# A change to a kernel

A Trainium2 kernel in raw Bass. Each change is traced through the code before it is run; then its result is given, and at the end why.

## The inputs

From the reference program:

~~~python
D_MODEL = 1024
BATCH = 1
SEQ = 512
DEPTH = 1
CHUNK = 64
MIX_WIDTH = D_MODEL
LRU_WIDTH = MIX_WIDTH // 2
ATT_WIDTH = MIX_WIDTH - LRU_WIDTH
LRU_BLOCKS = 8
LRU_BLOCK_W = LRU_WIDTH // LRU_BLOCKS
CONV_W = 4
LRU_C = 8.0
ATT_HEADS = 8
ATT_HEAD_DIM = ATT_WIDTH // ATT_HEADS
Q_BLOCK = 128
D_FF = -(-8 * D_MODEL // (3 * 256)) * 256
IN_COLS = 2 * LRU_WIDTH + 3 * ATT_WIDTH
EPS = 1e-6
GRID_W = 64
HEAD_DIM = 64
NA_HEADS = 8
NA_KH_MAX = 8
NA_KW = 16
NA_QBLK = 16
NA_BAND = 2 * NA_KW
NA_W = NA_HEADS * HEAD_DIM
GQA_HEADS = 8
GQA_KV_HEADS = 2
GQA_QBLK = 128
ROPE_THETA = 10000.0
GQA_Q_W = GQA_HEADS * HEAD_DIM
GQA_KV_W = GQA_KV_HEADS * HEAD_DIM
MEM_TOKENS = 256
MEM_HEADS = 4
MEM_HEAD_DIM = 128
MEM_W = MEM_HEADS * MEM_HEAD_DIM
N_BRANCH = 3
BRANCH_WIDTH = 512
GATE_W = N_BRANCH * D_MODEL
IN_W = 3 * NA_W + GQA_Q_W + 2 * GQA_KV_W + MEM_W + GATE_W
N_EXPERTS = 16
EC_CAPACITY_FACTOR = 2
D_FF_EXPERT = 1024
LN_EPS = 1e-5
RMS_EPS = 1e-6
NEG_INF = -1e30
def setup_inputs(seed=0):
    out = dict(first_inputs(seed))
    for name, value in second_inputs(seed + 1).items():
        if name != "x":
            out[name + "_2"] = value
    return out
def setup_inputs(seed=0):
    import zlib
    import numpy as np
    out = dict(_drawn_inputs(seed))
    spreads = {}
    factors = {'b_rg': 8.0,
     'b_ig': 8.0,
     'b_gate_2': 8.0,
     'na_rpb_2': 28.167,
     'gqa_q_gain_2': 8.0,
     'gqa_k_gain_2': 8.0,
     'ln2_b_2': 2.751}
    for name, (base, spread) in spreads.items():
        noise = np.random.default_rng([zlib.crc32(name.encode()), seed]).standard_normal(out[name].shape)
        drawn = base * np.exp(spread * noise) if base else spread * noise
        out[name] = __import__('jax').numpy.asarray(drawn.astype(out[name].dtype))
    for name, factor in factors.items():
        out[name] = (out[name] * factor).astype(out[name].dtype)
    return out
~~~

## The kernel

This version passes the check below. Parts that the changes do not touch are left out, as marked.

~~~python
from contextlib import ExitStack
import numpy as np
import concourse.bass as bass
from concourse import mybir
P = 128
S = 512
D = 1024
KT = D // P
TT = S // P
UC = 256
DFF = 2816
E = 16
CAP = 64
DFE = 1024
M = 256
QE = 4
RS = 13
# ... lines 18 to 21 left out
ALPHA = 2.0 ** 0.25
# ... lines 23 to 28 left out
AX = mybir.AxisListType.X
# ... lines 30 to 37 left out
    def __init__(self, kind, counts, after=None, kw=None, dst=None, src=None,
                 u=None, w=None, c0=0, K=KT, mode=None, evac=None, nt=S, row0=0, who=(), r0=0,
                 dh=None, dl=None, nf=0, T=TT, k0=0, cols=UC, scale=None, perm=False, f32=False, const=1.0, n0=0,
                 d=0, grow=None, rows=None,
                 att=None, h=0, half=0, n=0, hs=(), qt=(), nkt=(), a=None):
        self.kind, self.counts, self.after, self.kw, self.dst, self.src = kind, counts, after, kw, dst, src
        self.u, self.w, self.c0, self.K, self.mode, self.evac = u, w, c0, K, mode, evac
        self.nt, self.row0, self.who, self.r0 = nt, row0, who, r0
        self.dh, self.dl, self.nf, self.T, self.scale = dh, dl, nf, T, scale
        self.perm, self.f32, self.const, self.n0 = perm, f32, const, n0
        self.d, self.grow, self.rows = d, grow, rows
        self.k0, self.cols = k0, cols
# ... lines 50 to 53 left out
    at = {}
    for st in plan:
        st.at = dict(at)
# ... lines 57 to 60 left out
def build(nc, x, w_in, w_out, w_ffn_in, w_ffn_out, mem, w_in2, w_memkv, w_branch, w_out2, w_router,
# ... lines 62 to 64 left out
    def at(name, kb, shape, dt=F32):
        return nc.alloc_sbuf_tensor_at(name, shape, dt, offset=base + int(kb * 1024), align_bytes=32)
    def sem(name):
        return ctx.enter_context(nc.semaphore(name))
# ... lines 69 to 99 left out
    RAW = at("RAW", R0, [P, 2, KT * UC])
    RING = [at(f"RING{i}", kb, [P, 2048]) for i, kb in enumerate((*(R0 + 8 * i for i in range(8)), 181.5, 189.5, 197.5, 56, 16))]
    ONCE = {n: [at(f"ONCE{n}{h}", kb, [P, 1024]) for h, kb in enumerate(kbs)]
# ... lines 103 to 119 left out
    LNC = at("LNC", 180.9375, [P, 2, KT])
    GT = [at(f"GT{i}", kb, [P, 2, 2, S]) for i, kb in enumerate((72, 88, R0 + 40))]
    MG = at("MG", R0 + 48, [P, KT, S])
    X = at("X", 160.5, [P, TT, D])
# ... lines 124 to 127 left out
    ST = at("ST", 181, [P, 128])
# ... lines 129 to 138 left out
    SLOT = at("SLOT", 0.5625, [P, TT, E])
    CHO = at("CHO", 1, [P, 2, TT, E], F32R)
    CSUM = at("CSUM", 1.5, [P, 2, TT, E])
# ... lines 142 to 145 left out
    OHT = at("OHT", 4, [P, TT, QE * CAP], F32R)
    XS = [at(f"XS{i}", kb, [P, KT, QE, CAP]) for i, kb in enumerate((8, 48))]
    SS = at("SS", 24, [P, 2, S], F32R)
    HT = at("HT", 28, [P, 2, KT, P])
    SG = at("SG", 36, [P, DFE])
    YHM = at("YHM", 40, [P, D], F32R)
    YLM = at("YLM", 44, [P, D], F32R)
    Y7 = at("Y7", 48, [P, D])
    IOTA = at("IOTA", 205.5, [P, S])
    GCOL = at("GCOL", 180.8125, [P, E // 2])
    ICOL = at("ICOL", 180.875, [P, E // 2])
# ... lines 157 to 163 stand in the diff
    ROW7 = at("ROW7", 36, [P, D])
    AF = at("AF", 12, [32, 256])
    VAL = at("VAL", 14, [32, CAP])
    VSW = at("VSW", 14.25, [32, CAP])
    VMX = at("VMX", 14.5, [32, CAP])
    WR = at("WR", 34.25, [P, KT, 32])
    LGT = at("LGT", 15.5, [P, TT, E])
    X2H = at("X2H", 64, [P, TT, D], F32R)
    X2L = at("X2L", 80, [P, TT, D], F32R)
    ps = [ctx.enter_context(nc.psum_tensor(f"bank{i}", [P, 512], F32)) for i in range(8)]
    LIN, SB, TR, PV = ps[0:3], ps[3:5], ps[5:7], ps[7]
    TXB = [TR[0], TR[1], SB[0], SB[1]]
    ident = CST[:, C_ID:C_ID + P]
    ROWS = CST[0:16, C_LT:C_LT + 256]
    wr_rows = CST[:, C_NEG:C_NEG + KT * E].rearrange("p (k e) -> p k e", e=E)
    TX8 = [TR[0], TR[1], SB[0], SB[1], LIN[1], LIN[2], LIN[0], TR[0]]
# ... lines 180 to 182 left out
    raw_in = [sem(f"raw_in{i}") for i in range(2)]
    names = """w_hi w_lo res evA evD act_hi act_lo tx_ps tx_hi tx_lo ms sd rc nrm conv gmm sig ysm w0_hi w0_lo
               lexp lgl lt lm2 lsq lin lrec ysq yhi ylo grown qk mx e_ab p tr ptA ptD pv o rope rxn rope_p
               ms_hi ms_lo saved band0 band1 x2h x2l lgp lgs afp af top ixp rtok cols colg rcp pn ohi t1A t1D wrp xt_ps xtA xtD lgc lg2 sq ass rat lrs asq arc fms fsd fnr ftn""".split()
    names.extend(["rms_q", "rsd_q"])
    s = {n: sem(n) for n in names}
    x_in = [sem(f"x_in{t}") for t in range(TT)]
    consts_in, vec_in, mem_in, rows_in, b48_in, xre_in, out_in, bd_in, bd0, moe_in = (
        sem(n) for n in "consts_in vec_in mem_in rows_in b48_in xre_in out_in bd_in bd0 moe_in".split())
    xd = nc.dram_tensor("x_saved", (S, D), F32, kind="Internal").ap().rearrange("(t p) d -> p t d", p=P)
    win_rpb = nc.dram_tensor("win_rpb", (16, 120, 48), F32, kind="Internal").ap()
    win_in = sem("win_in")
    rows2_in = sem("rows2_in")
    wr_in = sem("wr_in")
    lnc_in = sem("lnc_in")
    gfin_in = sem("gfin_in")
    late_in = sem("late_in")
    def wait(e, name, values, less=0):
# ... lines 201 to 211 left out
    def unit(w, c0, K, mode, evac, dst=None, src="x", nt=S, row0=0, k0=0, split=0, **kw):
# ... lines 213 to 243 left out
    def in_parts(*args, parts, **kw):
        made = []
        def part(i):
# ... lines 247 to 254 left out
    def tx(src, dh, dl, nf, T, scale=None, perm=False, f32=False, const=1.0, **kw):
# ... lines 256 to 259 left out
    def rms(src, dst, d, grow=None, **kw):
# ... lines 261 to 309 left out
    rms(X, XN, D, ready=x_in)
    tx(XN, XH, XL, KT, TT, scale=V_GMIX, feeds="x", by_token=True)
# ... lines 312 to 351 left out
    def halves(part):
# ... lines 353 to 365 left out
    rms(X, XN, D, after=plan[-1])
    memv(0)()
    tx(XN, XH, XL, KT, TT, scale=V_GFFN, feeds="x")
# ... lines 369 to 439 left out
    tx(GQT, QG, None, 4, TT, f32=True, const=0.125, loose=True)
# ... lines 441 to 493 left out
    class Chain:
        def __init__(self, e, name):
            self.e, self.s, self.n = e, sem(name), 0
        def link(self, ins):
            ins.then_inc(self.s, 1)
            self.n += 1
            self.e.wait_ge(self.s, self.n)
# ... lines 501 to 506 left out
    def pieces(a, b):
        bank = TR[b][:, :].rearrange("p (k q) -> p k q", k=2)
# ... lines 509 to 545 left out
    def features(a):
# ... lines 547 to 553 left out
        if a.att == "gqa":
            q = slice(a.half * P, a.half * P + P)
            return PV[:, 0:P], hi[:, a.h, q], lo[:, a.h, q]
        hi, lo = (v[:, a.h, :].rearrange("p (r b c) -> p b c r", r=8, b=4)[:, a.half] for v in (hi, lo))
        return PV[:, 0:P].rearrange("p (c r) -> p c r", c=16), hi, lo
# ... lines 559 to 562 left out
    def rotate(engine, link, t, two, i, factors, op):
        xn = rope_views()[0]
        for n, col in enumerate(factors):
# ... lines 566 to 571 left out
        return engine.tensor_tensor(kk[:, :, i::2], two[:, 0, 8:10], two[:, 1, 8:10], op)
    QUADS = E // QE
    ring_in = [sem(f"ring_in{i}") for i in range(RS)]
    once_in = {n: sem(f"once_in{n}") for n in ONCE}
    used_half = sem("used_half")
    row1_ps, spread1, row_ps, spread, resid, whole = (sem(n) for n in "row1_ps spread1 row_ps spread resid whole".split())
    (used, oht, ssr, gth, xsc, su, hm, tp, hc, yh, yl, sct, acc) = (
        sem(n) for n in "used oht ssr gth xsc su hm tp hc yh yl sct acc".split())
    GU = [LIN[0], LIN[1], LIN[2], PV]
    YB = [[LIN[2], PV] if g % 2 else SB for g in range(E // 2 - 2)] + [[LIN[2], PV], LIN[0:2]]
    ZB = [SB, TR]
    gu_v = w_gu[0].rearrange("e (k p) f -> p (e k) f", p=P)
    dn_v = w_down[0].rearrange("e (i p k) d -> p (e i) (k d)", k=2, p=P)
    todo = [(kind, 2 * q + i) for q in range(QUADS) for kind in "GD" for i in range(2)]
    order = [(kind, g, c) for kind, g in todo for c in range(16 if kind == "G" else 8)]
    chunks = len(order)
    done_at = {(kind, g): n + 1 for n, (kind, g, c) in enumerate(order)}
    ringed = [n for n in range(chunks) if n not in ONCE]
# ... lines 590 to 603 stand in the diff
            if kind == "G":
                return gu_v[:, 8 * (2 * g + c % 2) + c // 2, :]
            return dn_v[:, (2 * g + c % 2) * 4 + c // 2, :]
        def load(n):
            src, r = source(n), ring_place(n)
            if r is not None:
                sp.dma_start(RING[r % RS][:, :], src).then_inc(ring_in[r % RS], 16)
                return
            for h in range(2):
                if n == AFTER_LOGITS and h:
                    sp.wait_ge(s["lg2"], 1)
                sp.dma_start(ONCE[n][h][:, :], src[:, 1024 * h:1024 * h + 1024]).then_inc(once_in[n], 16)
        wait(sp, "pv", total)
        for r in (2, 3, 4, 8, 9, 10):
            load(ringed[r])
        wait(sp, "ms_hi", total)
        wait(sp, "ms_lo", total)
        for r in (5, 6, 7):
            load(ringed[r])
        wait(sp, "w_lo", total)
        for r in (0, 1):
            load(ringed[r])
        wait(sp, "res", total)
        for n in (*ringed[RS - 2:RS], 15, 34, 38, AFTER_LOGITS):
            load(n)
        sp.wait_ge(s["x2l"], TT)
        sp.wait_ge(s["xt_ps"], KT)
        for n in IN_X:
            load(n)
        def slot_free(n):
            sp.wait_ge(used, ringed[ring_place(n) - RS] + 1)
        for n in range(0, HALVED, 2):
            for h in range(2):
                sp.wait_ge(*((used, n + 2) if h else (used_half, n // 2 + 1)))
                for r in (RS + n, RS + n + 1):
                    src, c = source(ringed[r]), slice(1024 * h, 1024 * h + 1024)
                    sp.dma_start(RING[r % RS][:, c], src[:, c]).then_inc(ring_in[r % RS], 16)
# ... lines 641 to 654 stand in the diff
        sp.wait_ge(out_in, 16 * TT)
        sp.wait_ge(rows_out, 32)
    def experts_pool(pool, link):
        pool.wait_ge(gth, KT)
        pool.dma_start(ROWS[:, :], rows[1:5].rearrange("i (k c) -> (i k) c", c=256)).then_inc(rows2_in, 16)
        pool.wait_ge(gth, KT * QUADS)
        for t in range(TT):
            link(nc.gpsimd.tensor_tensor(RES[:, t, :], X2H[:, t, :].bitcast(F32), X2L[:, t, :].bitcast(F32),
# ... lines 663 to 669 left out
        for t in range(TT):
            pool.wait_ge(s["x2h"], TT + t + 1)
            nc.gpsimd.tensor_tensor(X2L[:, t, :], X[:, t, :], X2H[:, t, :].bitcast(F32),
                                    ALU.subtract).then_inc(s["x2l"], 1)
        pool.wait_ge(spread, 4)
        for t in range(TT):
            pool.wait_ge(s["ftn"], t + 1)
            nc.gpsimd.tensor_tensor(X[:, t, :], X[:, t, :], LN2R[:, 1, :], ALU.add).then_inc(s["fnr"], 1)
        pool.wait_ge(s["ftn"], TT + 1)
        nc.gpsimd.tensor_tensor(ROW6[:, :], ROW6[:, :], LN2R[:, 1, :], ALU.add).then_inc(s["fnr"], 1)
        def chosen_rows(row, j):
            pool.indirect_dma_start(out[0], bass.IndirectOffsetOnAxis(ap=IDX[:, j:j + 1], axis=0), row[:, :], None,
                                    bounds_check=S - 1, oob_is_err=False).then_inc(rows_out, 16)
        pool.wait_ge(dup, 1)
        pool.wait_ge(s["fnr"], TT + 1)
# ... lines 685 to 691 stand in the diff
        act.preload_act_table_set("exp_and_others")
        wait(act, "pv", total)
        act.dma_start(IOTA[:, :], consts[:, C_IOTA:C_IOTA + S]).then_inc(moe_in, 16)
        act.wait_ge(lnc_in, 32)
        for k in range(0, KT, 2):
            act.wait_ge(s["xt_ps"], k + 1)
            A(X2T[:, k, :], TX8[k][:, :], ACT.Identity, scale=LNC[:, 0, k:k + 1],
              bias=LNC[:, 1, k:k + 1]).then_inc(s["xtA"], 1)
        act.wait_ge(s["lgp"], 1)
        A(LGP[:, :], PV[:, :], ACT.Copy).then_inc(s["lgc"], 1)
        act.wait_ge(s["lgs"], 1)
        A(LGT[:, :, :], LGT[:, :, :], ACT.Exp).then_inc(s["afp"], 1)
        for t in range(EARLY, TT):
# ... lines 705 to 708 left out
            A(X2H[:, t, :], X[:, t, :], ACT.Copy).then_inc(s["x2h"], 1)
        act.wait_ge(s["af"], 1)
        A(RTOK[:, :, 1:1 + E], LGT[:, :, :], ACT.Copy).then_inc(s["rtok"], 1)
        for c in (0, 33):
            A(RTOK[:, :, c:c + 1], CST[:, C_TC:C_TC + TT].unsqueeze(2), ACT.Copy).then_inc(s["rtok"], 1)
        A(LTR[:, :], CST[:, C_LT:C_LT + P], ACT.Identity, scale=-1.0,
          bias=CST[:, C_ONE:C_ONE + 1]).then_inc(s["rtok"], 1)
        A(ONR[:, :], ones, ACT.Copy).then_inc(s["rtok"], 1)
        def outputs(g):
# ... lines 718 to 728 stand in the diff
              scale=ALPHA).then_inc(spread1, 1)
        def rows_spread(q):
            act.wait_ge(row_ps, q + 1)
            A(LN2R[:, q // 2, 512 * (q % 2):512 * (q % 2) + 512], TR[1][:, :], ACT.Copy).then_inc(spread, 1)
        def root(n):
            act.wait_ge(s["fms"], n + 1)
            A(ST[:, S_STD[n]:S_STD[n] + 1], ST[:, S_MEAN[n] + 1:S_MEAN[n] + 2], ACT.Sqrt,
              bias=CST[:, C_EPS5:C_EPS5 + 1]).then_inc(s["fsd"], 1)
        def scaled(n):
            act.wait_ge(fct, n + 1)
            rows = X[:, n, :] if n < TT else ROW6[:, :]
            A(rows, rows, ACT.Copy, scale=ST[:, S_REC[n]:S_REC[n] + 1]).then_inc(s["ftn"], 1)
        def tokens(p, batches):
            for d in (2 * j + i for j in batches for i in range(2)):
                act.wait_ge(gth, KT * p + d + 1)
                bank = SB[d % 2][:, 0:QE * CAP]
                A(XS[p % 2][:, d, :, :], bank.rearrange("p (e c) -> p e c", e=QE), ACT.Identity,
                  scale=LNC[:, 0, d:d + 1], bias=LNC[:, 1, d:d + 1]).then_inc(xsc, 1)
# ... lines 747 to 752 left out
        def hidden(g):
            for i in range(2):
                act.wait_ge(tp, 2 * g + i + 1)
                bank = (LIN if g == LAST else TR)[i]
                A(HT[:, g % 2, 4 * i:4 * i + 4, :], bank[:, :].rearrange("p (f s) -> p f s", s=P),
                  ACT.Copy).then_inc(hc, 1)
        tokens(0, range(4))
        for kind, g in todo:
            if kind == "D":
# ... lines 762 to 766 left out
                if g < LAST:
                    act.wait_ge(used, done_at["D", g])
# ... lines 769 to 777 left out
            if g == LAST - 1:
                for t in range(TT):
                    act.wait_ge(whole, t + 1)
                    A(X2H[:, t, :], X[:, t, :], ACT.Copy).then_inc(s["x2h"], 1)
# ... lines 782 to 798 left out
    def experts_dve(dve, chain):
        V, link = nc.vector, chain.link
# ... lines 801 to 824 left out
        V.tensor_reduce(THR[:, :], VMX[:, :], AX, ALU.min).then_inc(s["top"], 1)
# ... lines 826 to 843 left out
        def slot_columns(p):
            dve.wait_ge(s["cols"], p + 1)
# ... lines 846 to 857 left out
        def outputs(g):
            for h in range(2):
                dve.wait_ge(yh, 2 * g + h + 1)
                c = slice(512 * h, 512 * h + 512)
                V.scalar_tensor_tensor(YLM[:, c], YB[g][h][:, :], GCOL[:, g:g + 1],
                                       YHM[:, c].bitcast(F32), ALU.mult, ALU.subtract).then_inc(yl, 1)
        def accumulate(g, k):
            dve.wait_ge(sct, 8 * g + k + 1)
            xs = X[:, k // 2, 512 * (k % 2):512 * (k % 2) + 512]
            if g == 0:
                V.tensor_copy(xs, TR[k % 2][:, :]).then_inc(acc, 1)
            else:
                V.tensor_tensor(xs, TR[k % 2][:, :], xs, ALU.add).then_inc(acc, 1)
# ... lines 871 to 875 left out
        def slots_of(g):
            V.tensor_scalar(SS[:, g % 2, :], IOTA[:, :], ICOL[:, g:g + 1], None, ALU.is_equal).then_inc(ssr, 1)
        def same_tokens():
            dve.wait_ge(ids, 1)
            V.memset(TWICE[:, :], 0.0)
            for j in range(2):
# ... lines 882 to 899 stand in the diff
        def deviation(n):
            dve.wait_ge(s["fsd"], n + 1)
            return V.reciprocal(ST[:, S_REC[n]:S_REC[n] + 1], ST[:, S_STD[n]:S_STD[n] + 1])
        def token_moments(t):
            moments(t, [X[:, t, 512 * h:512 * h + 512] for h in range(2)])
        def token_centred(t):
            link(centred(t, X[:, t, :], X[:, t, :], LN2R[:, 0, :]))
            deviation(t).then_inc(fct, 1)
        for idx, (kind, x) in enumerate(todo):
            if kind == "G":
# ... lines 910 to 919 left out
                if x == LAST:
                    dve.wait_ge(spread, 4)
                    dve.wait_ge(s["x2h"], 2 * TT)
                    dve.wait_ge(s["x2l"], 2 * TT)
# ... lines 924 to 931 left out
            elif x < LAST:
# ... lines 933 to 941 left out
                if x == LAST - 1:
                    dve.wait_ge(fsc, 1)
                    moments(TT, [SB[h][:, :] for h in range(2)])
                    for h in range(2):
                        c = slice(512 * h, 512 * h + 512)
                        ins = centred(TT, ROW6[:, c], SB[h][:, :], LN2R[:, 0, c])
                    link(ins)
# ... lines 949 to 955 stand in the diff
        link(ins)
        link(deviation(TT + 1))
        for h in range(2):
            c = slice(512 * h, 512 * h + 512)
            V.scalar_tensor_tensor(ROW7[:, c], ROW7[:, c], ST[:, S_REC[TT + 1]:S_REC[TT + 1] + 1], LN2R[:, 1, c],
                                   ALU.mult, ALU.add).then_inc(row7, 1)
    def experts_pe(pe):
        T = nc.tensor
        for name in ("o", "p", "ptA", "ptD", "tx_hi", "tx_lo"):
# ... lines 965 to 1000 left out
        pe.wait_ge(s["x2h"], 1)
# ... lines 1002 to 1004 left out
        T.transpose(LIN[1][:, 0:E], THR[0:E, :].to_broadcast([E, P]), ident[0:E, 0:E]).then_inc(s["ixp"], 1)
# ... lines 1006 to 1019 left out
        pe.wait_ge(s["x2l"], TT)
        def gather(p, d):
            if d == 0:
                pe.wait_ge(oht, 2 * p + 1)
                if p:
                    pe.wait_ge(yl, max(2, 2 * (2 * p - 2)))
# ... lines 1026 to 1034 left out
        def columns(p, scattered):
            if scattered:
                pe.wait_ge(acc, scattered)
            for j in range(2):
                for t in range(TT):
                    ins = T.matmul(TR[1][:, 34 * j:34 * j + 34], OHT[:, t, P * j:P * j + P], RTOK[:, t, :],
                                   start=t == 0, stop=t == TT - 1)
            ins.then_inc(s["cols"], 1)
        def scatter(g, k):
            t, c = slice(k // 2 * P, k // 2 * P + P), slice(512 * (k % 2), 512 * (k % 2) + 512)
            if k == 0:
                pe.wait_ge(yh, 2 * g + 2)
                pe.wait_ge(yl, 2 * g + 2)
# ... lines 1048 to 1051 left out
                pe.wait_ge(acc, 8 * g + k - 1)
            T.matmul(TR[k % 2][:, :], SS[:, g % 2, t], YHM[:, c], start=True, stop=False)
            T.matmul(TR[k % 2][:, :], SS[:, g % 2, t], YLM[:, c], start=False, stop=True).then_inc(sct, 1)
        def slot_ids():
            pe.wait_ge(s["colg"], QUADS)
            pe.wait_ge(xsc, KT * QUADS)
            pe.wait_ge(yl, 2 * (LAST - 2))
            for j in range(2):
                ins = T.transpose(SB[0][:, P * j:P * j + P], ICOL[:, LAST - 1 + j:LAST + j].to_broadcast([P, P]), ident)
            ins.then_inc(ids, 1)
        def own_rows(j, h):
            if j == 0 and h == 0:
                pe.wait_ge(dup, 1)
                pe.wait_ge(s["x2h"], 2 * TT)
                pe.wait_ge(s["x2l"], 2 * TT)
            if j and h:
                pe.wait_ge(spread, 4)
            c = slice(512 * h, 512 * h + 512)
            for t in range(TT):
                T.matmul(ZB[j][h][:, :], OHT[:, t, P * j:P * j + P], X2H[:, t, c], start=t == 0, stop=False)
                T.matmul(ZB[j][h][:, :], OHT[:, t, P * j:P * j + P], X2L[:, t, c], start=False, stop=False)
        def same_rows(j):
            for h in range(2):
                c = slice(512 * h, 512 * h + 512)
                T.matmul(ZB[j][h][:, :], DUP[:, j, :], YHM[:, c], start=False, stop=False)
                ins = T.matmul(ZB[j][h][:, :], DUP[:, j, :], YLM[:, c], start=False, stop=j == 0)
            if j == 0:
                ins.then_inc(fsc, 1)
        def hidden(g, scattered):
            pe.wait_ge(hm, 2 * g + 2)
            if scattered:
                pe.wait_ge(acc, scattered)
            banks = LIN if g == LAST else TR
            for f in range(KT):
                c = slice(f // 2 * 2 * P + f % 2, f // 2 * 2 * P + 2 * P, 2)
                ins = T.transpose(banks[f // 4][:, f % 4 * P:f % 4 * P + P], SG[:, c], ident)
                if f % 4 == 3:
                    ins.then_inc(tp, 1)
        def spread_row(bank, first, landed):
            for h in range(2):
                r = first + h
                ins = T.matmul(bank[:, 256 * h:256 * h + 256], ident[0:16, r:r + 1].to_broadcast([16, P]), ROWS[:, :],
                               start=True, stop=True)
            ins.then_inc(landed, 1)
        def landed(n):
            r = ring_place(n)
            if r is None:
                pe.wait_ge(once_in[n], 32)
            elif n < chunks - 2:
                pe.wait_ge(ring_in[r % RS], 16 * (r // RS + 1 + (r >= RS and r % RS < HALVED)))
        def gate_up(g, c, n):
# ... lines 1103 to 1105 left out
            for b in range(4):
                if c == 1 and g:
# ... lines 1108 to 1111 left out
                    else:
                        pe.wait_ge(hm, 2 * g + b - 3)
                        if g % 2 == 0:
                            pe.wait_ge(yl, 2 * g + b - 3)
                T.matmul(GU[b][0:CAP, :], XS[p % 2][:, k, e, :], weight(n - 1, 512 * b), start=k == 0, stop=k == KT - 1)
                ins = T.matmul(GU[b][CAP:P, :], XS[p % 2][:, k, e + 1, :], weight(n, 512 * b),
# ... lines 1118 to 1121 left out
        def down(g, c, n):
            r = c // 2
            if r == 0:
                pe.wait_ge(hc, 2 * g + 2)
                if g == LAST - 1:
                    pe.wait_ge(hm, 2 * LAST + 2)
                elif g % 2:
                    pe.wait_ge(hm, 2 * g + 2)
                elif g:
# ... lines 1131 to 1144 stand in the diff
                ins.then_inc(used, 2)
        for d in range(2):
            gather(0, d)
        scattered = 0
        for n, (kind, x, c) in enumerate(order):
            if c == 0:
# ... lines 1151 to 1154 left out
            if (kind, x) == ("D", 1) and c == 6:
# ... lines 1156 to 1163 left out
            if c % 2:
# ... lines 1165 to 1170 left out
                if kind == "D" and x % 2 == 0 and 0 < x < LAST - 1 and c == 7:
                    pe.wait_ge(hc, 2 * x + 4)
                    columns(x // 2 + 1, 8 * scattered)
                if (kind, x) == ("D", LAST - 3) and c in (1, 5):
                    for h in range(2):
                        if c == 1:
                            pe.wait_ge(rows2_in, 16)
                            pe.wait_ge(su, 2 * LAST - 2)
                        else:
                            pe.wait_ge(spread1, h + 1)
                        spread_row(LIN[h], 4 * (c // 4) + 2 * h, row1_ps)
                if (kind, x) == ("G", LAST - 1) and c == 9:
                    slot_ids()
                if (kind, x) == ("G", LAST - 1) and c == 15:
                    own_rows(0, 0)
                if (kind, x) == ("G", LAST) and c == 1:
                    own_rows(0, 1)
                if (kind, x) == ("G", LAST) and c in (13, 15):
                    own_rows(1, c // 2 - 6)
                if (kind, x) == ("G", LAST) and 4 < c < 12:
                    q = c // 2 - 2
                    if q:
                        pe.wait_ge(spread, q)
                    else:
                        pe.wait_ge(acc, 8 * scattered)
                        pe.wait_ge(hc, 2 * LAST)
                    spread_row(TR[1], 8 + 2 * q, row_ps)
                if prev and prev[0] == "D" and prev[1] < LAST - 1 and c < 7:
                    if c == 1:
                        pe.wait_ge(hc, 4 * (prev[1] // 2 + 1))
                    for k in ((0, 1, 2), (3, 4, 5), (6, 7))[c // 2]:
                        scatter(prev[1], k)
                    scattered = prev[1] + 1
                if (kind, x) == ("D", LAST) and c == 1:
                    pe.wait_ge(yh, 2 * LAST)
# ... lines 1206 to 1214 stand in the diff
    def _(sp):
        for t in range(TT):
            sp.dma_start(X[:, t, :], xv[t]).then_inc(x_in[t], 16)
        for st in plan:
            if st.kind == "unit":
                u, K = st.u, st.K
                if u >= 2:
                    sp.wait_ge(s["w_lo"], u - 1)
                if u == 1:
                    sp.wait_ge(raw_in[0], 32)
                dst = RAW[:, u % 2, :K * st.cols].rearrange("p (k c) -> p k c", c=st.cols)
                if st.evac == "ffn":
                    for g in range(2):
                        src = st.w[:, g * DFF + st.c0:g * DFF + st.c0 + P].rearrange("(k p) c -> p k c", p=P)
                        sp.dma_start(dst[:, :, g * P:g * P + P], src).then_inc(raw_in[u % 2], 16)
                else:
                    src = st.w[st.row0:st.row0 + K * P, st.c0:st.c0 + st.cols].rearrange("(k p) c -> p k c", p=P)
                    for h in range(2):
                        kk = slice(h * K // 2, (h + 1) * K // 2)
                        sp.dma_start(dst[:, kk, :], src[:, kk, :]).then_inc(raw_in[u % 2], 16)
                if u == 1:
                    sp.dma_start(MEMT[:, :, :], mem[0].rearrange("(t p) d -> p t d", p=P)).then_inc(mem_in, 16)
                    for a, b in ((C_LT, C_ONE), (C_COS, C_N1)):
                        sp.dma_start(CST[:, a:b], consts[:, a:b]).then_inc(late_in, 16)
# ... lines 1239 to 1241 left out
    def _(pool):
# ... lines 1243 to 1261 left out
        for st in plan:
# ... lines 1263 to 1271 left out
            elif st.kind == "band":
                wait(pool, "evA", st.at)
                wait(pool, "evD", st.at)
                cols = slice(256 * st.half, 256 * st.half + 256)
                bs = (0, 8, 24, 32)[st.h]
                for b in range(2):
                    for a in range(2):
                        pool.dma_start(VB[(2 * b + a) * 32:(2 * b + a) * 32 + 32, st.h, :, cols],
                                       VN[a * 64 + bs:a * 64 + bs + 32, b::2, cols]).then_inc(s[f"band{st.half}"], 16)
# ... lines 1281 to 1287 left out
            elif st is router:
                pool.wait_ge(s["wrp"], 1)
                for t in range(TT):
                    if t == EARLY:
                        pool.wait_ge(s["af"], 1)
                    pool.wait_ge(s["x2h"], t + 1)
                    nc.gpsimd.tensor_tensor(X2L[:, t, :], X[:, t, :], X2H[:, t, :].bitcast(F32),
                                            ALU.subtract).then_inc(s["x2l"], 1)
# ... lines 1296 to 1310 left out
    def _(act):
        chain = Chain(act, "act_chain")
        link = chain.link
        A = nc.scalar.activation
# ... lines 1315 to 1320 left out
        def split_hi(u):
# ... lines 1322 to 1328 left out
            if u == 0:
                A(WH[:, 0, :n // 2], RAW[:, 0, :n // 2], ACT.Copy).then_inc(s["w0_hi"], 1)
                return
            A(WH[:, u % 2, :n], RAW[:, u % 2, :n], ACT.Copy).then_inc(s["w_hi"], 1)
        def evacuate(st, now):
# ... lines 1334 to 1339 left out
            for r in now.now:
                n, who = st.r0 + r, st.who[r]
                bank = LIN[lin_of[n]]
                if st.evac == "ffn" and r == 1:
                    act.wait_ge(s["evD"], res_shares[n][1])
                    f = st.kw["f"]
                    A(AH[:, f, :], FP[:, f % 2, :], ACT.Copy).then_inc(s["act_hi"], 1)
# ... lines 1347 to 1386 left out
        for st in plan:
# ... lines 1388 to 1393 left out
            elif k == "tx":
                for f in range(st.nf):
                    act.wait_ge(s["tx_ps"], st.n0 + f + 1)
                    src, dst = TXB[(st.n0 + f) % 4][:, :st.T * P], st.dh[:, f, :]
                    if "by_token" in st.kw:
                        src = ps[f][:, :]
                    scale = st.const if st.scale is None else vec(st.scale + f)
                    A(dst, src, ACT.Copy, scale=scale).then_inc(s["tx_hi"], 1)
                    if "by_token" in st.kw and f == KT // 2 - 1:
                        half = slice(KT // 2 * UC, KT * UC)
                        A(WH[:, 0, half], RAW[:, 0, half], ACT.Copy).then_inc(s["w_hi"], 1)
            elif k == "rms" and "ready" in st.kw:
                for t in range(TT):
# ... lines 1407 to 1410 left out
                    A(ST[:, 4 + t:5 + t], ST[:, t:t + 1], ACT.Sqrt, scale=1.0 / st.d, bias=eps6).then_inc(s["sd"], 1)
                split_hi(0)
                act.wait_ge(vec_in, 16)
            elif k == "rms":
# ... lines 1415 to 1417 left out
                for t in range(TT):
# ... lines 1419 to 1422 left out
                    A(ST[:, 4 + t:5 + t], ST[:, t:t + 1], ACT.Sqrt, scale=1.0 / st.d, bias=eps6).then_inc(s["sd"], 1)
            elif k == "ln":
                for t in range(TT):
# ... lines 1426 to 1432 left out
                    if t < EARLY:
                        act.wait_ge(s["t1A"], t + 1)
                        A(X2H[:, t, :], X[:, t, :], ACT.Copy).then_inc(s["x2h"], 1)
# ... lines 1436 to 1467 left out
            elif k == "lnorm":
                act.wait_ge(s["res"], st.r0 + 1)
                A(ST[:, 32:36], LIN[lin_of[st.r0]][:, 0:TT], ACT.Sqrt, scale=1.0 / 512, bias=eps6).then_inc(s["evA"], 1)
                act.preload_act_table_set("sigmoid_and_others")
            elif k == "lsplit":
                wait(act, "res", st.after.end)
                for c in range(4):
                    A(XH[:, c, :], YL_[:, c, :], ACT.Copy, scale=vec(V_GLRU + c)).then_inc(s["yhi"], 1)
# ... lines 1476 to 1491 left out
            elif k == "asum":
                act.wait_ge(s["asq"], 1)
                A(ST[:, 36:40], ST[:, 124:128], ACT.Sqrt, scale=1.0 / 512, bias=eps6).then_inc(s["arc"], 1)
            elif k == "O" and st.a.att == "stick":
# ... lines 1496 to 1498 left out
                A(hi, src, ACT.Copy, scale=vec(V_GATT + st.a.h)).then_inc(s["ohi"], 1)
            elif k == "O":
# ... lines 1501 to 1504 left out
                A(hi, src, ACT.Copy).then_inc(s["ohi"], 1)
            elif k == "msplit":
                wait(act, "evD", st.at)
                wait(act, "res", st.at)
                for f in range(st.n0, st.n0 + st.n):
                    A(XH[:, f, :], MG[:, f, :], ACT.Copy, scale=0.5).then_inc(s["ms_hi"], 1)
        experts_act(act, chain)
    @block.vector
    def _(dve):
        chain = Chain(dve, "dve_chain")
        link = chain.link
        V = nc.vector
# ... lines 1517 to 1530 left out
        def evacuate(st, now):
            for r in now.now:
# ... lines 1533 to 1535 left out
                bank = LIN[lin_of[n]]
# ... lines 1537 to 1539 left out
                if st.evac == "ffn":
                    f = st.kw["f"]
                    dve.wait_ge(s["evA"], res_shares[n][0])
                    V.tensor_tensor(FP[:, f % 2, :], bank[:, :], FG[:, f % 2, :], ALU.mult).then_inc(s["evD"], 1)
# ... lines 1544 to 1547 left out
                elif st.evac == "accX":
                    dve.wait_ge(s["evD"], st.at["evD"])
                    if "part" in st.kw:
                        dve.wait_ge(s["rat" if st.kw["part"] else "lrs"], 1)
# ... lines 1552 to 1555 left out
                    V.tensor_tensor(xs, shaped(st, bank), xs, ALU.add).then_inc(s["evD"], 1)
# ... lines 1557 to 1565 left out
                elif st.evac == "mixX":
                    dve.wait_ge(xre_in, 16)
                    V.scalar_tensor_tensor(xs, xs, ALPHA, shaped(st, bank), ALU.mult, ALU.add).then_inc(s["evD"], 1)
                elif st.evac == "branch":
                    dve.wait_ge(s["evA"], now.at["evA"])
                    m, g = MG[:, 2 * st.kw["j"] + r, :], gate_home(st.kw["g"], st.kw["j"])[:, r, :]
                    if st.kw["g"] == 0:
                        V.scalar_tensor_tensor(m, g, 1.0, bank[:, :], ALU.add, ALU.mult).then_inc(s["evD"], 1)
# ... lines 1574 to 1576 left out
                else:
                    V.tensor_copy(st.dst(r), shaped(st, bank)).then_inc(s["evD"], 1)
# ... lines 1579 to 1605 left out
        def maxima(a):
            n, v = a.n, [0, 0]
            for i in range(0 if a.att == "na" else 2, 3):
                for j in range(2):
# ... lines 1610 to 1626 left out
                    else:
                        V.tensor_reduce(ST[:, 16 + c:17 + c], src, AX, ALU.max, negate=True).then_inc(s["mx"], 1)
# ... lines 1629 to 1671 left out
        for st in plan:
# ... lines 1673 to 1706 left out
            elif k == "rms":
                if st is fin:
                    dve.wait_ge(gfin_in, 16)
                for t in range(TT):
# ... lines 1711 to 1714 left out
                    V.tensor_scalar(st.dst[:, t, :], st.src[:, t, :], r, None, ALU.mult).then_inc(s["nrm"], 1)
# ... lines 1716 to 1719 left out
            elif k == "ln":
# ... lines 1721 to 1728 left out
                V.tensor_copy(WR[:, :, 0:E], wr_rows).then_inc(s["wrp"], 1)
# ... lines 1730 to 1809 left out
    def _(pe):
        T = nc.tensor
        pe.wait_ge(consts_in, 32)
        def product(st, now):
# ... lines 1814 to 1846 left out
            for r in now.now:
                n = st.r0 + r
                bank = LIN[lin_of[n]]
# ... lines 1850 to 2028 left out
    for at, f in ((C_COS, np.cos), (C_SIN, np.sin)):
# ... lines 2030 to 2032 left out
def kernel(**inputs):
# ... lines 2034 to 2036 left out
    def cols(v):
# ... lines 2038 to 2056 left out
~~~

## The check

Each version is built for the chip and then run in the instruction-level simulator with its race detector on. The run must end, and the outputs must be finite and agree with the reference within bounds. A version can fail by a data race, a semaphore race, a deadlock, NaN or inf, wrong values, a read of memory that it has not written, or a refusal by the build. The simulator fills memory that was never written with NaN and refuses most reads of bytes that still belong to an earlier tile.

## Change 1, to the kernel above

~~~diff
--- before.py
+++ after.py
@@ -157,7 +157,7 @@
     LN2R = at("LN2R", 8, [P, 2, D])
     DUP = at("DUP", 24, [P, 2, P], F32R)
     DUP7 = at("DUP7", 25, [P, P])
-    TWICE = at("TWICE", 25.5, [P, 2])
+    TWICE = at("TWICE", 25.5, [P, 3])
     IDF = at("IDF", 25.53125, [P, 2])
     IDX = at("IDX", 25.5625, [P, 2], U32)
     ROW6 = at("ROW6", 0, [P, D])
@@ -590,14 +590,17 @@
     place_of = {n: r for r, n in enumerate(ringed)}
     def ring_place(n):
         return place_of.get(n)
-    def weight(n, f):
+    def weight(n, f, wide=512):
         r = ring_place(n)
-        return ONCE[n][f // 1024][:, f % 1024:f % 1024 + 512] if r is None else RING[r % RS][:, f:f + 512]
+        return ONCE[n][f // 1024][:, f % 1024:f % 1024 + wide] if r is None else RING[r % RS][:, f:f + wide]
     LAST = E // 2 - 1
-    last_in = [sem(f"last_in{h}") for h in range(2)]
+    LAST_COLS = (slice(0, 512), slice(512, 768), slice(768, D))
+    last_in = [sem(f"last_in{i}") for i in range(len(LAST_COLS))]
     row_half, fsc, fct = sem("row_half"), sem("fsc"), sem("fct")
     ids, dup, rows_out, row7 = (sem(n) for n in "ids dup rows_out row7".split())
-    S_STD, S_REC, S_MEAN, S_PART = (4, 5, 6, 7, 118, 30), (8, 9, 10, 11, 119, 31), (96, 98, 100, 102, 116, 28), (48, 60, 72, 84, 104, 16)
+    S_STD, S_REC, S_MEAN, S_PART = (4, 5, 6, 7, 118, 42), (8, 9, 10, 11, 119, 43), (96, 98, 100, 102, 116, 40), (48, 60, 72, 84, 104, 16)
+    def in_bank(banks, c):
+        return banks[c.start // 512][:, c.start % 512:c.start % 512 + c.stop - c.start]
     def experts_sp(sp):
         def source(n):
             kind, g, c = order[n]
@@ -641,14 +644,13 @@
         for n in ringed[RS + HALVED:-2]:
             slot_free(n)
             load(n)
-        for h in range(2):
+        for i, c in enumerate(LAST_COLS):
             for n in (chunks - 2, chunks - 1):
-                if h == 0:
+                if i == 0:
                     slot_free(n)
                 src = dn_v[:, (2 * LAST + n % 2) * 4 + 3, :].rearrange("p (k d) -> p k d", k=2)
                 slot = RING[ring_place(n) % RS][:, :].rearrange("p (k d) -> p k d", k=2)
-                c = slice(512 * h, 512 * h + 512)
-                sp.dma_start(slot[:, :, c], src[:, :, c]).then_inc(last_in[h], 16)
+                sp.dma_start(slot[:, :, c], src[:, :, c]).then_inc(last_in[i], 16)
         for t in range(TT):
             sp.wait_ge(s["fnr"], t + 1)
             sp.dma_start(out[0].rearrange("(t p) d -> t p d", p=P)[t], X[:, t, :]).then_inc(out_in, 16)
@@ -685,7 +687,6 @@
         pool.wait_ge(out_in, 16 * TT)
         chosen_rows(ROW6, 0)
         pool.wait_ge(row7, 2)
-        pool.wait_ge(rows_out, 16)
         chosen_rows(ROW7, 1)
     def experts_act(act, chain):
         A = nc.scalar.activation
@@ -718,11 +719,13 @@
             act.wait_ge(s["colg"], g // 2 + 1)
             if g and g < LAST:
                 act.wait_ge(sct, 8 * g)
-            dst = Y7 if g == LAST else YHM
+            if g == LAST:
+                for i, c in enumerate(LAST_COLS):
+                    act.wait_ge(row_half, i + 1)
+                    A(Y7[:, c], in_bank(YB[g], c), ACT.Copy, scale=GCOL[:, g:g + 1]).then_inc(yh, 1)
+                return
             for h in range(2):
-                if g == LAST:
-                    act.wait_ge(row_half, h + 1)
-                A(dst[:, 512 * h:512 * h + 512], YB[g][h][:, :], ACT.Copy, scale=GCOL[:, g:g + 1]).then_inc(yh, 1)
+                A(YHM[:, 512 * h:512 * h + 512], YB[g][h][:, :], ACT.Copy, scale=GCOL[:, g:g + 1]).then_inc(yh, 1)
         def residual_rows(q):
             act.wait_ge(row1_ps, q + 1)
             A(LN1R[:, q // 2, 512 * (q % 2):512 * (q % 2) + 512], LIN[q % 2][:, :], ACT.Copy,
@@ -882,18 +885,20 @@
                 V.tensor_scalar(DUP[:, j, :], SB[0][:, P * j:P * j + P], ICOL[:, LAST - 1:LAST], None, ALU.is_equal)
             link(V.tensor_scalar(DUP7[:, :], SB[0][:, P:2 * P], ICOL[:, LAST:LAST + 1], None, ALU.is_equal))
             V.tensor_reduce(TWICE[CAP:P, 0:1], DUP[CAP:P, 0, 0:CAP].bitcast(F32), AX, ALU.add)
-            link(V.tensor_reduce(TWICE[CAP:P, 1:2], DUP7[CAP:P, 0:CAP], AX, ALU.add))
-            link(V.scalar_tensor_tensor(IDF[:, :], TWICE[:, :], float(2 * S), ICOL[:, LAST - 1:LAST + 1],
+            V.tensor_reduce(TWICE[CAP:P, 1:2], DUP7[CAP:P, 0:CAP], AX, ALU.add)
+            link(V.tensor_reduce(TWICE[:, 2:3], DUP[:, 1, :].bitcast(F32), AX, ALU.add))
+            link(V.scalar_tensor_tensor(IDF[:, :], TWICE[:, 0:2], float(2 * S), ICOL[:, LAST - 1:LAST + 1],
                                         ALU.mult, ALU.add))
+            link(V.scalar_tensor_tensor(IDF[:, 0:1], TWICE[:, 2:3], float(2 * S), IDF[:, 0:1], ALU.mult, ALU.add))
             V.tensor_copy(IDX[:, :], IDF[:, :]).then_inc(dup, 1)
-        def moments(n, halves):
-            for h in range(2):
+        def moments(n, parts):
+            for i, part in enumerate(parts):
                 if n > TT:
-                    dve.wait_ge(fsc, h + 2)
-                ins = V.bn_stats(ST[:, S_PART[n] + 6 * h:S_PART[n] + 6 * h + 6], halves[h])
+                    dve.wait_ge(fsc, max(i, 1) + 1)
+                ins = V.bn_stats(ST[:, S_PART[n] + 6 * i:S_PART[n] + 6 * i + 6], part)
             link(ins)
-            V.bn_aggr(ST[:, S_MEAN[n]:S_MEAN[n] + 2],
-                      ST[:, S_PART[n]:S_PART[n] + 12].rearrange("p (i c) -> p i c", i=2)).then_inc(s["fms"], 1)
+            V.bn_aggr(ST[:, S_MEAN[n]:S_MEAN[n] + 2], ST[:, S_PART[n]:S_PART[n] + 6 * len(parts)].rearrange(
+                "p (i c) -> p i c", c=6)).then_inc(s["fms"], 1)
             dve.wait_ge(s["fms"], n + 1)
         def centred(n, dst, src, gain):
             return V.scalar_tensor_tensor(dst, src, ST[:, S_MEAN[n]:S_MEAN[n] + 1], gain, ALU.subtract, ALU.mult)
@@ -949,7 +954,7 @@
                     deviation(TT).then_inc(fct, 1)
             if idx + 1 < len(todo) and todo[idx + 1][0] == "D" and todo[idx + 1][1] < LAST - 1:
                 slots_of(todo[idx + 1][1])
-        moments(TT + 1, [TR[h][:, :] for h in range(2)])
+        moments(TT + 1, [TR[i // 2][:, 256 * (i % 2):256 * (i % 2) + 256] for i in range(4)])
         for h in range(2):
             c = slice(512 * h, 512 * h + 512)
             ins = centred(TT + 1, ROW7[:, c], TR[h][:, :], LN2R[:, 0, c])
@@ -1131,14 +1136,15 @@
                     pe.wait_ge(yl, 2 * g)
                 if g % 2 == 0 and 0 < g < LAST - 1:
                     pe.wait_ge(xsc, 4 * g + 16)
-            for h in range(2):
+            for i, c in enumerate(LAST_COLS if n == chunks - 1 else (slice(0, 512), slice(512, D))):
                 if n == chunks - 1:
-                    pe.wait_ge(last_in[h], 32)
+                    pe.wait_ge(last_in[i], 32)
                 for k in range(2):
                     for e in range(2):
-                        ins = T.matmul(YB[g][h][e * CAP:e * CAP + CAP, :], HT[:, g % 2, 2 * r + k, CAP * e:CAP * e + CAP],
-                                       weight(n - 1 + e, D * k + 512 * h),
-                                       start=r == 0 and k == 0, stop=r == 3 and k == 1)
+                        ins = T.matmul(in_bank(YB[g], c)[e * CAP:e * CAP + CAP, :],
+                                       HT[:, g % 2, 2 * r + k, CAP * e:CAP * e + CAP],
+                                       weight(n - 1 + e, D * k + c.start, c.stop - c.start),
+                                       start=r == 0 and k == 0, stop=r == 3 and k == 1 and c.stop % 512 == 0)
                 if n == chunks - 1:
                     ins.then_inc(row_half, 1)
             if n < chunks - 1:
@@ -1206,9 +1212,10 @@
                     pe.wait_ge(yl, 2 * LAST)
                     same_rows(0)
                     same_rows(1)
-        for h in range(2):
-            pe.wait_ge(yh, E - 1 + h)
-            T.matmul(TR[h][:, :], DUP7[:, :], Y7[:, 512 * h:512 * h + 512], start=False, stop=True).then_inc(fsc, 1)
+        for i, c in enumerate(LAST_COLS):
+            pe.wait_ge(yh, E - 1 + i)
+            T.matmul(in_bank(TR, c), DUP7[:, :], Y7[:, c], start=False,
+                     stop=c.stop % 512 == 0).then_inc(fsc, 1)
     block = ctx.enter_context(nc.Block())
     xv = x[0].rearrange("(t p) d -> t p d", p=P)
     @block.sync
~~~

### Trace

1. The hunks in order.
- `TWICE` grows to `[P, 3]` at 25.5 KiB.
- `weight` gains `wide`. `LAST_COLS` is 0:512, 512:768, 768:1024. There are three `last_in` semaphores. The last `ST` columns move to 42, 43, 40. `in_bank` is new.
- SP: the last two chunks load in three column pieces.
- Pool: `wait_ge(rows_out, 16)` is removed between the two scatters to `out[0]`.
- ScalarE `outputs(LAST)`: three copies from `YB[7]` to `Y7`, gated by `row_half`, each incrementing `yh`.
- VectorE `same_tokens`: a third reduce and a second update of `IDF[:, 0:1]`.
- `moments` takes any number of parts and waits `fsc` at `max(i, 1) + 1`.
- The last `moments` call reads four 256-column parts of `TR`.
- PE `down`: the last chunk is split by `LAST_COLS`, with new `stop` flags.
- PE tail: three matmuls into `TR`, each incrementing `fsc`.

2. Space. `TWICE` takes 12 bytes at byte 26112, and `IDF` starts at 26144, so they do not overlap. `memset(TWICE[:, :])` covers the new column, which the reduce also writes on all partitions. `S_PART[5] = 16` with four parts fills `ST` columns 16 to 39. The mean lands in 40 and 41, the deviation in 42 and the reciprocal in 43. All lie below `S_PART[0] = 48`. Earlier printed users of 32:40 belong to finished phases.

3. SP loads. Each piece issues two DMAs of 16, so each `last_in[i]` reaches 32, matching `pe.wait_ge(last_in[i], 32)`. `slot_free(n)` at `i == 0` frees the whole slot for all three pieces. `weight(n - 1 + e, D * k + c.start, wide)` gives 512:768 and 1536:1792 for piece 1, which are the columns `last_in[1]` covers.

4. The removed Pool wait. Can both scatters write one row of `out[0]`? `DUP[p, 1, j]` compares `ICOL[j, 7]` with `ICOL[p, 6]`. Its row sum is nonzero when the token of slot `p` in group 6 also appears in group 7. That row's index gains at least 1024 and is dropped by `bounds_check=S - 1`. The written rows are therefore disjoint in value. The access patterns still both name all of `out[0]` with nothing ordering them. Whether the detector judges by resolved index, the Trainium skill does not say. This is a possible race at the very end. Separately, SP waits only for `rows_out >= 32`, the full count, so no partial value is awaited any longer.

5. VectorE neighbours in `same_tokens`. The three reduces write different columns, and the `link` on the third precedes the first `scalar_tensor_tensor`. The formerly linked second reduce is now covered by the increment of the instruction behind it, the way the first was. The second update reads `IDF[:, 0:1]` after a `link`, and the copy to `IDX` follows another `link`. Its two tensor inputs both start at partition 0.

6. PE `down` for `g = 7`, `n = chunks - 1`, `r = 3`. `YB` has six entries from the comprehension plus two, so `YB[7] = LIN[0:2]`.
- `i = 0`: wait `last_in[0]`, four matmuls into `LIN[0][:, 0:512]`, `row_half = 1`.
- `i = 1`: wait `last_in[1]`, four matmuls into `LIN[1][:, 0:256]`, `stop` false, `row_half = 2`.
- `i = 2`: wait `last_in[2]`, four matmuls into `LIN[1][:, 256:512]`, `row_half = 3`.

`start` is false at `r = 3`, so no written-bits are cleared and both pieces add onto the sums of `r = 0..2`. The values are right in isolation.

7. ScalarE `outputs(7)`.
- `i = 0`: after `row_half >= 1`, it reads `LIN[0]` while the PE writes `LIN[1]`. These are different banks.
- `i = 1`: after `row_half >= 2`, it reads `in_bank(YB[7], 512:768) = LIN[1][:, 0:256]` on all 128 partitions.
- `i = 2`: after `row_half >= 3`, it reads `LIN[1][:, 256:512]`.

Is the `i = 1` read ordered against the PE's piece 2? The PE's only wait between pieces 1 and 2 is `pe.wait_ge(last_in[2], 32)`, a DMA semaphore. Its first wait on ScalarE is `pe.wait_ge(yh, E - 1 + i)` in the tail loop, which comes after those matmuls. ScalarE's wait of 2 does not cover piece 2 either. Piece 2 writes partitions 0:64 and 64:128, so all four quadrants of `LIN[1]`. The Trainium skill, "PSUM — Partial Sum Buffer", states that two engines on one bank and quadrant collide even at disjoint columns, and that guarding goes by bank rather than address. This is a PE write and a ScalarE read of bank `LIN[1]` with no order between them. Before the change each `row_half` step released a whole finished bank. The read also falls before the group's `stop`. The same page allows a mid-group read only when it is synchronised, and this one is not.

8. The tail and `fsc`. `yh` stands at 14 after groups 0 to 6 and reaches 15, 16 and 17, matching waits of `E - 1 + i`. `fsc` is 1 from `same_rows(0)`, then:
- 2 after `TR[0][:, 0:512]`
- 3 after `TR[1][:, 0:256]`
- 4 after `TR[1][:, 256:512]`

`moments(5)` waits 2, 2, 3, 4 for parts 0 to 3, so all counts are reachable and no deadlock arises. Each part's bytes are complete when read.

9. The banks in that loop. Parts 0 and 1 read `TR[0]` while the PE writes `TR[1]`, which is clean. Part 2 reads `TR[1][:, 0:256]` after `fsc >= 3`. The third matmul writes `TR[1][:, 256:512]` after `yh >= 17` only, a ScalarE semaphore. Nothing orders VectorE's part 2 against it, so this is a second bank conflict of the same kind, on `TR[1]`. `centred` follows the `fms` wait, which lies behind `fsc >= 4`, and is ordered.

10. Build. The matmul widths are 512 and 256, each inside one bank. The `bn_aggr` view is `[P, 4, 6]` over equal parts of 256. `row7` and the final `rows_out` count are unchanged. The lines that call `outputs(LAST)` are left out. No printed operand breaks a stated rule.

11. Weighing. Counts, space and values hold. Three unordered pairs remain. The first met is the ScalarE read of `LIN[1]` against the PE's piece 2, whose order is missing on every schedule. The second is the VectorE read of `TR[1]` against the last matmul. The last is the pair of scatters to `out[0]`, which is possible only if the detector goes by access pattern. All three fall in one class. A pass would need a detector that tracks PSUM by byte and scatters by resolved row. The forecast is a data race, a PSUM bank conflict on `LIN[1]`.

Verdict before the run: it fails with a data race (chance of passing: 14 in 100).

### Result

The version failed with a data race.

~~~text
PsumBankConflict: PSUM bank conflict (core 0): Activation READ(bank1) and the earlier PE WRITE(bank1) both use PSUM bank 1, partitions 0-31, and nothing orders them: the earlier instruction is PE instruction #6608 and engine Activation is only synchronized with PE instructions through #6607.
Prior Instruction I-14366 :  PE Matmult wait:S[last_in2]>=32 out=[dt.float32@bank1_set+256:[[512, 64], [1, 256]]] in=[dt.float32@RING2_82_set+768:[[2048, 128], [1, 256]], dt.float32@HT_147_set+1792:[[2048, 128], [1, 64]]] start_tensor_calc=False stop_tensor_calc=False tile_size=(128, 64) tile_position=(0, 0) 
Current Instruction I-2805 : ACT Activation wait:S[row_half]>=2 out=[dt.float32@Y7_151_set+512:[[1024, 128], [1, 256]]] in=[dt.float32@bank1_set:[[512, 128], [1, 256]], 0, dt.float32@GCOL_153_set+7:[[8, 128], [1, 1]], 0] func=ActivationFunctionType.Copy  update:S[yh]++1
~~~

## Trying a fix

Step 7 found it: Activation's `row_half` wait of 2 covers PE #6607, while #6608, the `last_in2` Matmult, writes `bank1`, `LIN[1]`. Step 9 found the same slip on `TR[1]`. Each reader must wait for its bank's last piece: `row_half` 3, `fsc` 4. The loads and matmuls stay split.

~~~diff
--- before.py
+++ after.py
@@ -722,5 +722,5 @@
             if g == LAST:
                 for i, c in enumerate(LAST_COLS):
-                    act.wait_ge(row_half, i + 1)
+                    act.wait_ge(row_half, 2 * min(i, 1) + 1)
                     A(Y7[:, c], in_bank(YB[g], c), ACT.Copy, scale=GCOL[:, g:g + 1]).then_inc(yh, 1)
                 return
@@ -895,5 +895,5 @@
             for i, part in enumerate(parts):
                 if n > TT:
-                    dve.wait_ge(fsc, max(i, 1) + 1)
+                    dve.wait_ge(fsc, 2 * (i // 2) + 2)
                 ins = V.bn_stats(ST[:, S_PART[n] + 6 * i:S_PART[n] + 6 * i + 6], part)
             link(ins)
~~~

ScalarE now waits 1, 3, 3 and VectorE 2, 2, 4, 4, so both writes to a bank precede its first read. The PE reaches `row_half` 3 without ScalarE and `fsc` 4 without VectorE, so no cycle arises. The remaining risk is the unordered pair of scatters to `out[0]`: their rows are disjoint, but a detector that judges by access pattern may refuse them. The left-out lines add a smaller risk. Chance of passing: 71 in 100.

The patched version passed the check.

The run confirms that the patched version passes the check; it was not run on a chip. The patch cures the fault at `LIN[1]`. Its `fsc` half was not tested alone. It gives up the ScalarE copy of 512:768 and VectorE's third `bn_stats` beside the PE's last piece. "Each reader must wait for its bank's last piece" is too strong: a free bank for the third piece would also do.

## Why change 1 failed

The rule comes from the Trainium skill, "PSUM — Partial Sum Buffer": two engines on one bank and quadrant collide even at disjoint columns. Before the change, each `row_half` step, and each `fsc` step of the tail, released a whole finished bank.

A chip would be harmed whenever the two accesses overlap in time: that page reports `PSUM_COLLISION`, status 1004 and wrong reads (not run).

The trace in hindsight. Step 7 decided it, and it holds. Step 4's doubt is settled for the simulator only: the patched version has no wait for the first scatter's completion between the two scatters and passed, which says nothing about the chip. Step 9's conflict on `TR[1]` was never reached; the patched version orders that pair by the `fsc` wait of 4. Steps 2 and 10 rested partly on left-out lines: other users of the moved `ST` columns and the callers of `outputs(LAST)`.

To carry over. When a matmul output is split into finer column pieces released one at a time, map each piece to its PSUM bank. Check that no reader starts on a bank and quadrant that the PE still has to write without a wait between them.
